# A change to a kernel

A Trainium2 kernel in raw Bass. Each change is traced through the code before it is run; then its result is given, and at the end why.

## The inputs

From the reference program:

~~~python
D_MODEL = 1024
BATCH = 1
SEQ = 1024
DEPTH = 1
CHUNK = 64
N_MEM = 256
RMS_EPS = 1e-6
ATT_HEADS = 16
ATT_KV_HEADS = 2
ATT_HEAD_DIM = 64
ATT_GROUP = ATT_HEADS // ATT_KV_HEADS
ATT_DIM = ATT_HEADS * ATT_HEAD_DIM
KV_DIM = ATT_KV_HEADS * ATT_HEAD_DIM
ATT_WINDOW = 128
WIN_CHUNKS = ATT_WINDOW // CHUNK
BAND = WIN_CHUNKS * CHUNK
NEG_INF = -1e30
RWKV_HEAD = 64
RWKV_HEADS = D_MODEL // RWKV_HEAD
RWKV_DIM = RWKV_HEADS * RWKV_HEAD
LORA_W = 64
LORA_A = 64
LORA_G = 128
RWKV_SHIFT_SIZES = (RWKV_DIM, RWKV_DIM, RWKV_DIM, LORA_W, LORA_A, LORA_G)
RWKV_SHIFT_DIM = 3 * RWKV_DIM + LORA_W + LORA_A + LORA_G
GN_EPS = 64e-5
IN_SIZES = (ATT_DIM, KV_DIM, KV_DIM, RWKV_SHIFT_DIM, D_MODEL, D_MODEL)
D_IN = ATT_DIM + 2 * KV_DIM + RWKV_SHIFT_DIM + 2 * D_MODEL
X_HEADS = 4
X_HEAD_DIM = D_MODEL // X_HEADS
D_FF = 2816
kernel_name = 'hybrid_swa_sinks_rwkv7_macaron_block'
~~~

The reference program's inputs, by name, type and shape:

~~~text
x: float32 [1, 1024, 1024]
mem: float32 [1, 256, 1024]
ffn1_norm: float32 [1, 1024]
ffn1_w_gate: float32 [1, 1024, 2816]
ffn1_w_up: float32 [1, 1024, 2816]
ffn1_w_down: float32 [1, 2816, 1024]
mix_norm: float32 [1, 1024]
w_in: float32 [1, 1024, 6656]
attn_sinks: float32 [1, 16]
rwkv_mu: float32 [1, 3328]
rwkv_w0: float32 [1, 1024]
rwkv_w2: float32 [1, 64, 1024]
rwkv_a0: float32 [1, 1024]
rwkv_a2: float32 [1, 64, 1024]
rwkv_g2: float32 [1, 128, 1024]
rwkv_k_k: float32 [1, 1024]
rwkv_k_a: float32 [1, 1024]
rwkv_r_k: float32 [1, 16, 64]
rwkv_ln_w: float32 [1, 1024]
rwkv_ln_b: float32 [1, 1024]
w_out: float32 [1, 1024, 1024]
cross_norm: float32 [1, 1024]
mem_norm: float32 [1, 1024]
w_cq: float32 [1, 1024, 1024]
w_ckv: float32 [1, 1024, 2048]
w_co: float32 [1, 1024, 1024]
ffn2_norm: float32 [1, 1024]
ffn2_w_gate: float32 [1, 1024, 2816]
ffn2_w_up: float32 [1, 1024, 2816]
ffn2_w_down: float32 [1, 2816, 1024]
final_norm: float32 [1024]
~~~

## The kernel

This version passes the check below. Parts that the changes do not touch are left out, as marked.

~~~python
import concourse.bass as bass
from concourse import mybir
from contextlib import ExitStack
import numpy as np
F32 = mybir.dt.float32
F32R = mybir.dt.float32r
ACT = mybir.ActivationFunctionType
ALU = mybir.AluOpType
AX = mybir.AxisListType
ds = bass.ds
P = 128
SBUF_WORDS = 53200
BASE_WORDS = 10180
D = 1024
KT = D // P
T = 1024
HALF = 512
# ... lines 18 to 20 left out
PAIRS = 8
# ... lines 22 to 33 left out
def constants():
    row, col = np.arange(P)[:, None], np.arange(P)[None, :]
    i, j = row % CH, np.arange(CH)[None, :]
    parts = {"ident": row == col, "stack_ident": i == j, "bd_ones": row // CH == col // CH,
             "ones": np.ones((P, 2)), "dist": np.abs(i + CH - col),
             "neg_slope": -2.0 ** (-8.0 * (2 * np.arange(PAIRS)[None, :] + row // CH + 1) / 16),
# ... lines 40 to 49 left out
    where, at = {}, 0
# ... lines 51 to 54 left out
def build(nc, d, out, x_spill, m_spill, h_spill, a_spill):
    table, where = constants()
    ctx = ExitStack()
    with ctx:
        def sem(name):
            return ctx.enter_context(nc.semaphore(name))
# ... lines 61 to 64 left out
        bank = ctx.enter_context(nc.psum_tensor("bank", [P, 8, 512], F32))
        class Region:
            def __init__(self, at):
                self.at = at
            def __call__(self, *dims):
# ... lines 70 to 78 left out
                elif len(dims) == 3:
# ... lines 80 to 92 left out
        def open_work(scope):
            work[0] = scope.enter_context(nc.sbuf_tensor(f"work{len(opened)}", [P, SBUF_WORDS - BASE], F32))
# ... lines 95 to 238 left out
        def ffn(done, w_gate, w_up, w_down, norm_name):
# ... lines 240 to 247 left out
            def two_parts(name, *dims):
                return [scope.enter_context(nc.sbuf_tensor(f"{name}_{part}{done}", [P, *dims], F32R))
                        for part in ("high", "low")]
            work[0] = scope.enter_context(nc.sbuf_tensor(f"ffn_work{done}", [P, raw_words + 2 * T // 2 + post_words],
# ... lines 252 to 261 left out
            sums = {"one": post[0:2], "two": post[2:4], "three": post[4:6]}
            a_raw = [s_one.rearrange("p a b c -> p (a b c)")[:, i * HALF:(i + 1) * HALF] for i in range(2)]
            panel = [raw[0].rearrange("p a b c -> p (a b c)")[:, i * T:(i + 1) * T] for i in range(4)]
            A_BANK, B_BANK, C_BANK = (0, 1), (2, 3), (4, 5)
# ... lines 266 to 303 left out
            with nc.Block() as block:
                @block.sync
                def _(sp):
# ... lines 307 to 324 left out
                    for g in range(GROUPS):
# ... lines 326 to 330 left out
                        elif g + 2 == GROUPS:
# ... lines 332 to 368 left out
                def _(pe):
                    mm = nc.tensor.matmul
                    nrm.pe(pe)
                    for g in range(GROUPS):
                        for k, name in enumerate(ORDER):
                            q = PRODUCTS * g + k
                            for e in range(2):
# ... lines 376 to 380 left out
                                elif name == A12 and g > 0:
                                    pe.wait_ge(s_added, 6 * (g - 1) + 2)
                                elif name == S1 and g > 0:
                                    pe.wait_ge(s_added, 6 * (g - 1) + 5 + e)
                                elif name in (S2, S3, A22):
                                    pe.wait_ge(s_copied, 6 * g + {S2: 0, S3: 2, A22: 4}[name] + e + 1)
                                elif name == S4:
# ... lines 388 to 391 left out
                                for kt in range(KT // 2):
                                    if g == 0 and e == 0:
                                        pe.wait_ge(s_blow, 4 * k + kt + 1)
                                    for wp, hp in ((0, 0), (0, 1), (1, 0)):
                                        last = mm(bank[:, bk, :], w[wp][:, q % RING, kt, e], h[hp][:, k, kt],
                                                  start=fresh and kt + wp + hp == 0,
                                                  stop=kt == KT // 2 - 1 and wp == 1, skip_group_check=True)
                                last.then_inc(s_prod, 1)
                    for p in range(STEPS):
                        pe.wait_ge(s_low, LAST + p + 1)
                        pe.wait_ge(s_alow, p + 1)
                        for o in range(KT):
# ... lines 404 to 409 left out
                            elif p == NF:
                                pe.wait_ge(s_out, o + 1)
                            for wp, ap in ((0, 0), (0, 1), (1, 0)):
                                last = mm(bank[:, BANK_OF[o], :],
                                          w[wp][:, (LAST + p) % RING].rearrange("p a b c -> p (a b) c")[:, o],
                                          h[ap][:, B11, p % 4], start=p % NF == 0 and wp + ap == 0,
                                          stop=p % NF == NF - 1 and wp == 1)
# ... lines 417 to 421 left out
                def _(act):
# ... lines 423 to 441 left out
                    def round_weights(q):
# ... lines 443 to 447 left out
                        elif name in (S1, S2, S3, S4):
                            act.wait_ge(s_sum, 4 * g + {S1: 1, S3: 2, S2: 3, S4: 4}[name])
                        round_high(q, weight_of(g, name))
                    def round_input(k):
                        for kt in range(KT // 2):
                            if k == B11:
                                act.wait_ge(nrm.done, KT * nrm.n0 + kt + 1)
                            elif k == B21:
                                act.wait_ge(nrm.done, KT * nrm.n0 + 4 + kt + 1)
                            elif k in SUMS_BEFORE:
# ... lines 458 to 473 left out
                    def first_weights(kt):
                        if kt == 4:
                            round_weights(0)
                        elif kt == 6:
# ... lines 478 to 482 left out
                    for k in range(2, PRODUCTS):
# ... lines 484 to 488 left out
                        elif k == 3:
                            round_weights(RING + 1)
                            silu(0, 0)
                        elif k == 4:
# ... lines 493 to 495 left out
                        elif k == 5:
                            round_weights(RING + 3)
                    for g in range(GROUPS):
                        for k in range(PRODUCTS):
                            if g == 0 and k < 4:
                                continue
# ... lines 502 to 511 left out
                            elif k == 4:
                                silu(g, 1)
                            elif k == 6:
# ... lines 515 to 518 left out
                def _(dve):
# ... lines 520 to 530 left out
                    def weight_sum(g, name):
# ... lines 532 to 537 left out
                        elif name == S3:
                            ins = V.tensor_tensor(blk("A21"), blk("A11"), blk("A21"), ALU.subtract)
                        elif name == S2:
# ... lines 541 to 548 left out
                    def add(g, m):
                        first, bk, k = {0: (0, C_BANK, 1), 1: (4, B_BANK, 3), 2: (2, B_BANK, 6)}[m]
                        for e in range(2):
                            dve.wait_ge(s_prod, products_done(PRODUCTS * g + k, e))
                            dve.wait_ge(s_copied, 6 * g + {0: 0, 1: 4, 2: 2}[m] + e + 1)
                            V.tensor_tensor(post[first + e], bank[:, bk[e], :], post[first + e],
# ... lines 555 to 631 left out
        class Space:
            def __init__(self, t, at=0):
                self.t, self.at = t, at
            def __call__(self, *dims):
# ... lines 636 to 641 left out
                elif len(dims) == 3:
                    v = v.rearrange("p (a b c) -> p a b c", a=dims[0], b=dims[1])
                return v
        THREE = ((0, 0), (0, 1), (1, 0))
        PARTS = ("high", "low")
# ... lines 647 to 650 left out
        hA = [scope.enter_context(nc.sbuf_tensor(f"mix_h_{part}", [P, KT, HALF], F32R)) for part in PARTS]
        pw = [scope.enter_context(nc.sbuf_tensor(f"mix_panel_{part}", [P, 2, KT, P], F32R)) for part in PARTS]
# ... lines 653 to 657 left out
        def shared():
            own = ExitStack()
            hB = [own.enter_context(nc.sbuf_tensor(f"mix_h2_{part}", [P, KT, HALF], F32R)) for part in PARTS]
            space = Space(own.enter_context(nc.sbuf_tensor("shared_work", [P, free_words - 2 * KT * HALF], F32)))
            h = [[hA[w], hB[w]] for w in range(2)]
# ... lines 663 to 675 left out
            with nc.Block() as block:
# ... lines 677 to 699 left out
                def _(pool):
                    def subtract_panel(j):
                        pool.wait_ge(s_phigh, j + 1)
                        nc.gpsimd.tensor_tensor(pw[1][:, j % 2], panel[j % 3], pw[0][:, j % 2].bitcast(F32),
# ... lines 704 to 713 left out
                def _(pe):
                    nrm.pe(pe)
                    for j in range(5):
# ... lines 717 to 719 left out
                        for kt in range(KT):
                            if j == 0:
                                nrm.wait(pe, kt)
                            for n in range(2):
                                for wp, hp in THREE:
                                    last = nc.tensor.matmul(bank[:, 2 * (j % 3) + n, :], pw[wp][:, j % 2, kt],
                                                            h[hp][n][:, kt], start=kt + wp + hp == 0,
                                                            stop=kt == KT - 1 and wp == 1)
# ... lines 728 to 737 left out
                def _(act):
                    def round_panel(j):
                        act.wait_ge(s_pan[j % 3], loaded(j))
                        if j >= 2:
                            act.wait_ge(s_ready, j - 1)
                        nc.scalar.activation(pw[0][:, j % 2], panel[j % 3], ACT.Copy).then_inc(s_phigh, 1)
                    def first_panels(kt):
                        if 3 <= kt < 5:
                            round_panel(kt - 3)
                    nrm.act(act, None, first_panels)
                    dst = [kd[:, 0, CH:], kd[:, 1, CH:], vT[:, CH:], raw[:, 0, 1:], raw[:, 1, 1:]]
                    for j in range(5):
                        act.wait_ge(s_ready, j + 1)
                        if j + 2 < 5:
                            round_panel(j + 2)
# ... lines 753 to 781 left out
        def mixer():
# ... lines 783 to 785 left out
            ITER = 2 * PAIRS
            PROJ = ["k", "r", "v", "q", "ga", "gb"]
            NP = len(PROJ)
            UNITS = ITER * NP
# ... lines 790 to 796 left out
            zraw, zsave = a2(3, HALF + 1), a2(3, PAIRS)
# ... lines 798 to 804 left out
            state = a2(PAIRS, 2, CH)
# ... lines 806 to 812 left out
            half = a2(3, PAIRS)
# ... lines 814 to 821 left out
            n_st, z_st, x_st = by_chunk(work[:, 0:HALF]), by_chunk(work[:, HALF:T]), by_chunk(flat(prob_t)[:, 0:HALF])
            pex, pinv = ld, cum
            sems = {}
            def S(name):
                if name not in sems:
                    sems[name] = own.enter_context(nc.semaphore(name))
                return sems[name]
# ... lines 829 to 831 left out
                return m.unsqueeze(1).broadcast_to([m.shape[0], n, m.shape[1]])
            def two(bk):
                return bank[:, bk:bk + 2, :].rearrange("p a (c b) -> p (a c) b", b=P)
            def one(bk):
                return bank[:, bk, :].rearrange("p (c b) -> p c b", b=CH)
# ... lines 837 to 843 stand in the diff
            TERMS = 3 * KT
            def quarter(s):
                return divmod(s - SCORES, 4)
            s_raw = [sem(f"mix_panel_loaded{j}") for j in range(2)]
            s_lora = sem("lora_panels_loaded")
# ... lines 849 to 853 left out
            def col(unit):
                return COLS[PROJ[unit % NP]] + (unit // NP % PAIRS) * P
            with nc.Block() as block:
                @block.sync
                def _(sp):
                    def load(unit):
                        if unit >= UNITS:
                            return
                        if unit >= 2:
                            sp.wait_ge(S("panel_low"), unit - 1)
                        sp.dma_start(raw[unit % 2][:], w_in[:, :, col(unit):col(unit) + P]).then_inc(
                            s_raw[unit % 2], 16)
                    def load_lora(i):
                        at = i % PAIRS * P
# ... lines 868 to 872 left out
                    def write_merged(b):
                        sp.wait_ge(S("merged_ready"), b + 1)
                        at = b % PAIRS * T + b // PAIRS * HALF
                        sp.dma_start(m_spill[:, at:at + HALF], mrg[b % 2][:]).then_inc(s_mw[b % 2], 16)
                    def load_second_half():
                        sp.wait_ge(S("proj_ready"), NP * PAIRS)
                        for kt in range(KT):
                            for w in range(2):
                                sp.dma_start(hA[w][:, kt].bitcast(F32),
# ... lines 882 to 885 left out
                    for unit in range(2, NP + 2):
                        load(unit)
                    for i in range(ITER + 2):
                        if i + 1 < ITER:
                            load(NP * (i + 1) + 2)
                            load_lora(i + 1)
                            for j in range(3, NP + 2):
                                load(NP * (i + 1) + j)
                        if i == PAIRS - 2:
# ... lines 895 to 897 left out
                    for j in range(2):
                        sp.wait_ge(s_mw[j], 16 * PAIRS)
                @block.gpsimd
                def _(pool):
                    G = nc.gpsimd
                    def subtract_panel(unit):
                        if unit < UNITS:
                            pool.wait_ge(S("panel_high"), unit + 1)
                            G.tensor_tensor(pw[1][:, unit % 2], raw[unit % 2], pw[0][:, unit % 2].bitcast(F32),
                                            ALU.subtract).then_inc(S("panel_low"), 1)
                    def next_panel(i, j):
                        if i + 1 < ITER:
                            subtract_panel(NP * (i + 1) + j + 2)
                    def prepare(i):
                        p, live, out = i % PAIRS, i < ITER, i > 1
                        if live:
                            pool.wait_ge(S("proj_stored"), NP * i + 3)
                            if i < PAIRS:
# ... lines 916 to 930 left out
                        next_panel(i, 0)
                        if live:
# ... lines 933 to 938 left out
                        next_panel(i, 1)
                        if live:
                            pool.wait_ge(S("decay_ready"), 2 * i + 1)
                            ends = by_chunk(pin)[:, :, CH - 1:CH]
                            G.tensor_copy(pend[i % 2].unsqueeze(2), ends).then_inc(S("ends_ready"), 1)
                            G.tensor_tensor(ar[i % 2][:, :, 2, :], over_chunks(c("stack_ident")),
                                            ends.broadcast_to([P, NC, CH]), ALU.mult).then_inc(S("ends_ready"), 1)
                        if out:
                            pool.wait_ge(S("var_stored"), i - 1)
# ... lines 948 to 954 stand in the diff
                        G.tensor_tensor(x_st[:], x_st[:], over_chunks(c("join1")), ALU.mult).then_inc(
                            S("x_joined"), 1)
                        pool.wait_ge(S("x_joined"), i + 1)
                        G.tensor_tensor(x_st[:], x_st[:], over_chunks(c("stack_ident")), ALU.add).then_inc(
                            S("x0_ready"), 1)
                    G.memset(zraw[:, :, 0:1], 0.0).then_inc(s_zero, 1)
                    G.memset(minus_half[:], -0.5).then_inc(s_zero, 1)
                    pool.wait_ge(s_zero, 3)
                    for unit in range(NP + 2):
                        subtract_panel(unit)
                    for i in range(ITER + 2):
# ... lines 966 to 971 stand in the diff
                    def heads(out, lhs, rhs, start=True, stop=True):
# ... lines 973 to 991 stand in the diff
                        window = i // PAIRS * NC
                        first = NP * (i + 1)
                        def seen(name, k=1, j=1):
                            pe.wait_ge(S(name), i * k + j)
                        def seen_out(name, k=1, j=1):
                            pe.wait_ge(S(name), (i - 2) * k + j)
                        if live:
                            pe.wait_ge(S("proj_stored"), NP * i + 4)
                            for n in range(NC):
                                at = (window + n) * CH
# ... lines 1002 to 1013 stand in the diff
                            seen_out("state_ready", NC, NC)
                            mm(bank[:, C, :], c("centre"), y_sb[:], start=True, stop=True).then_inc(
                                S("centred"), 1)
                        if live:
                            seen("kk_squared")
                            seen("lora_stored")
                            for m in range(4):
                                last = mm(bank[:, F1, 2 * m:2 * m + 2], t1[:, m * P:(m + 1) * P],
                                          c("bd_ones")[:, ::CH], start=True, stop=True)
                            last.then_inc(S("kk_summed"), 1)
                            mm(bank[:, F0, :], lora[:, 1, :], ugT[:, tok], start=True,
                               stop=True).then_inc(S("lora_ready"), 1)
                        if more:
                            project(first + 1)
                        if out:
                            seen_out("yc_squared")
                            for m in range(4):
                                last = mm(bank[:, Y, 2 * m:2 * m + 2], ysq[:, m * P:(m + 1) * P],
                                          c("bd_ones")[:, ::CH], start=True, stop=True)
                            last.then_inc(S("var_ready"), 1)
                        if more:
                            project(first + 2)
                        if live:
                            seen("kk_spread")
                            for m in range(4):
                                last = nc.tensor.transpose(bank[:, F1, m * P:(m + 1) * P],
# ... lines 1040 to 1042 left out
                            for m in range(NC):
                                last = nc.tensor.transpose(two(F2)[:, m, :], prob[:, m, :], c("ident"))
                            last.then_inc(S("probs_transposed"), 1)
                        if more:
                            project(first + 3)
# ... lines 1048 to 1053 left out
                        if live:
                            seen("prob_t_stored")
                            seen("rk_ready")
                            mm(bank[:, F2, :], c("bd_ones"), t1[:], start=True, stop=True).then_inc(
                                S("bonus_ready"), 1)
                            seen("g_stored")
                            for n in range(NC):
                                for e in range(2):
                                    last = mm(hs(one(F0), e)[:, n, :], v_win[:, window + n, g * CH:(g + 1) * CH],
                                              prob_t[:, n, e * CH:(e + 1) * CH], start=True, stop=True)
# ... lines 1064 to 1070 stand in the diff
                        cur, old = ar[i % 2], ar[b % 2]
                        base_old, before_old, xt_old = base[b % 2], before[b % 2], xt[b % 2]
                        b_old, k_old, v_old = b_tok[b % 2], k_tok[b % 2], v_tok[b % 2]
                        xt_new = xt[i % 2]
                        def seen(name, k=1, j=1):
                            pe.wait_ge(S(name), i * k + j)
# ... lines 1077 to 1080 left out
                        def scores(bk, lhs, q):
                            for n in range(4 * q, 4 * q + 4):
                                for e in range(2):
                                    last = mm(hs(four(bk), e)[:, n % 4, :], hs(lhs, e)[:, n, :], rows(e, n),
                                              start=True, stop=True)
                            return last
                        def by_heads(bk, lhs, rhs, chunks):
                            for m, n in enumerate(chunks):
                                last = heads(one(bk)[:, m, :], lhs(n), rhs(n))
                            return last
                        def to_other(out, lhs, rhs):
                            for e in range(2):
                                last = mm(hs(out, 1 - e), hs(lhs, e), hs(rhs, e), start=True, stop=True)
                            return last
                        def score_slot(s):
                            every = range(NC)
                            if s == 0:
                                seen("rows_ready", 4, 4)
                                seen("oa_ready")
                                for n in every:
                                    heads(one(F0)[:, n, :], cur[:, n, 0, :], b_ch[:, n, :])
                                    last = to_other(one(F3)[:, n, :], cur[:, n, 0, :], b_ch[:, n, :])
                                last.then_inc(S("n_ready"), 1)
                            elif s == 1:
                                scores(F1, b_ch, 0).then_inc(S("b_scores_ready"), 1)
                            elif s == 2:
                                seen("bonus_used")
                                scores(F2, b_ch, 1).then_inc(S("b_scores_ready"), 1)
# ... lines 1109 to 1121 stand in the diff
                                by_heads(F0, lambda n: vm[:, n * CH:(n + 1) * CH], lambda n: c("stack_ident"),
                                         every).then_inc(S("v_tok_ready"), 1)
                            else:
                                seen("base_stored", 2, 1)
                                by_heads(F1, lambda n: k_ch[:, n, :], lambda n: cur[:, n, 2, :],
                                         every).then_inc(S("k_tok_ready"), 1)
                        def level_slot(n, k, beside=None):
                            q = k % 2
                            chunks = range(4 * q, 4 * q + 4)
                            if k < 2:
                                if n == 0:
                                    seen("xt0_ready", 2, q + 1)
                                    if q == 0:
                                        seen("base_stored", 2, 2)
                                    else:
                                        seen("before_stored", 2, 1)
                                else:
                                    seen("xt_added", 10, 2 * n - 1 + q)
                                for m, at in enumerate(chunks):
                                    last = to_other(one(ZB[q])[:, m, :], n_st[:, at, :], xt_new[:, at, :])
                                    if m == 3:
                                        last.then_inc(S("z_ready"), 1)
                                    if beside and m > 0:
                                        chain_step(*beside, m - 1)
                            else:
# ... lines 1147 to 1168 stand in the diff
                                heads(y, v_old[:, n, :], before_old[:, n, CH:P], stop=False)
                            if part in (None, 1):
                                heads(y, state[:, pb, n % 2, :], old[:, n, 1, :], start=False, stop=False)
                                heads(y, sa, base_old[:, n, CH:P], start=False).then_inc(S("y_ready"), 1)
                        def chain_step(n, k, part=None):
                            if k == 0:
                                if part in (None, 0):
                                    seen_back("state_ready", NC, n)
                                    heads(bank[:, C, 0:CH], before_old[:, n, 0:CH], v_old[:, n, :], stop=False)
                                    heads(bank[:, C, 0:CH], old[:, n, 0, :], state[:, pb, n % 2, :],
                                          start=False).then_inc(S("p1_ready"), 1)
                                if n > 0 and part != 0:
                                    outputs(n - 1, part and part - 1)
                            elif k == 1:
                                if part in (None, 0):
                                    seen_back("p1_stored", NC, n + 1)
                                    heads(bank[:, C, CH:2 * CH], xt_old[:, n, :], p1).then_inc(S("sa_ready"), 1)
                            else:
                                if part in (None, 0):
                                    seen_back("sa_stored", NC, n + 1)
                                    heads(bank[:, C, 2 * CH:3 * CH], k_old[:, n, :], v_old[:, n, :], stop=False)
                                if part in (None, 1):
                                    heads(bank[:, C, 2 * CH:3 * CH], b_old[:, n, :], sa, start=False).then_inc(
                                        S("state_sum_ready"), 1)
                        if back:
                            seen_back("xt_added", 10, 10)
                            if i > 1:
                                pe.wait_ge(S("yc_stored"), i - 1)
                                pe.wait_ge(S("merged_ready"), i - 1)
                        for s in range(SLOTS):
# ... lines 1199 to 1209 stand in the diff
                            outputs(NC - 1)
                    pe.wait_ge(s_zero, 3)
                    for unit in range(NP):
                        project(unit)
                    for i in range(ITER + 2):
                        prepare(i)
                        if i <= ITER:
                            solve(i)
                @block.scalar
                def _(act):
                    A = nc.scalar.activation
                    def round_panel(unit):
                        if unit < UNITS:
                            act.wait_ge(s_raw[unit % 2], 16 * (unit // 2 + 1))
                            if unit >= 2:
                                act.wait_ge(S("proj_ready"), unit - 1)
                            A(pw[0][:, unit % 2], raw[unit % 2], ACT.Copy).then_inc(S("panel_high"), 1)
                    def store(unit):
                        i, j = unit // NP, unit % NP
                        src = bank[:, unit % 2, :]
                        act.wait_ge(S("proj_ready"), unit + 1)
                        if j < 3:
                            if i > 0:
                                act.wait_ge(S("mixed"), 3 * i)
                            ins = A(zraw[:, j, 1:1 + HALF], src, ACT.Copy)
                        elif j == 3:
                            if i > 0:
                                act.wait_ge(S("att_scores_ready"), i)
                            ins = A(q_t[:], src, ACT.Copy)
                        else:
                            if i > 0:
                                act.wait_ge(S("oa_ready") if j == 4 else S("g_gated"), i)
                            ins = A((ga_t, gb_t)[j - 4][:], src, ACT.Tanh, scale=0.5)
                        ins.then_inc(S("proj_stored"), 1)
                    def prepare(i):
                        live, out = i < ITER, i > 1
                        p = i % PAIRS
                        def seen(name, k=1, j=1):
                            act.wait_ge(S(name), i * k + j)
                        def seen_out(name, k=1, j=1):
                            act.wait_ge(S(name), (i - 2) * k + j)
                        def next_unit(j):
                            if i + 1 < ITER:
                                store(NP * (i + 1) + j)
                                round_panel(NP * (i + 1) + j + 2)
# ... lines 1255 to 1257 left out
                        if live:
                            seen("lora_ready", 2, 1)
                            A(ld[:], bank[:, F0, :], ACT.Tanh, bias=half[:, 0, p:p + 1],
                              scale=0.5).then_inc(S("decay_tanh"), 1)
                            A(av[:], bank[:, F1, :], ACT.Tanh, bias=half[:, 1, p:p + 1],
# ... lines 1263 to 1274 left out
                        next_unit(0)
                        if live:
# ... lines 1277 to 1283 left out
                        if live:
                            seen("lora_ready", 2, 2)
                            A(g_raw[:], bank[:, F0, :], ACT.Copy, scale=0.5).then_inc(S("g_stored"), 1)
                        next_unit(1)
                        next_unit(2)
                        if live:
                            seen("probs_transposed")
                            A(flat(prob_t), flat(bank[:, F2:F2 + 2, :]), ACT.Copy, scale=0.5).then_inc(
                                S("prob_t_stored"), 1)
                        next_unit(3)
                        if live:
                            seen("bonus_used")
# ... lines 1296 to 1302 stand in the diff
                            act.wait_ge(S(name), i + 1)
                        def seen_back(name, n):
                            act.wait_ge(S(name), b * NC + n + 1)
                        if live:
                            seen("n_ready")
                            A(flat(x_st), bank[:, F3, :], ACT.Copy).then_inc(S("x_copied"), 1)
                        for s in range(SLOTS):
                            if live and s == 3:
                                seen("b_tok_ready")
                                A(flat(b_tok[i % 2]), bank[:, P1, :], ACT.Copy).then_inc(S("b_tok_stored"), 1)
                            elif live and s == 6:
                                seen("v_tok_ready")
                                A(flat(v_tok[i % 2]), bank[:, F0, :], ACT.Copy).then_inc(S("v_tok_stored"), 1)
                            elif live and s == 7:
                                seen("k_tok_ready")
                                A(flat(k_tok[i % 2]), bank[:, F1, :], ACT.Copy).then_inc(S("k_tok_stored"), 1)
                            if back and s >= FIRST_CHAIN:
# ... lines 1320 to 1323 left out
                                elif k == 1:
# ... lines 1325 to 1328 left out
                    round_panel(0)
                    round_panel(1)
                    for unit in range(NP):
                        store(unit)
                        round_panel(unit + 2)
                    for i in range(ITER + 2):
# ... lines 1335 to 1340 stand in the diff
                    steps = [0]
                    def mark(ins):
                        steps[0] += 1
                        ins.then_inc(S("dve_step"), 1)
                        return steps[0]
                    def after(step):
                        dve.wait_ge(S("dve_step"), step)
                    def prepare(i):
                        live, out = i < ITER, i > 1
                        p, b2 = i % PAIRS, i - 2
                        cur = ar[i % 2]
                        def seen(name, k=1, j=1):
                            dve.wait_ge(S(name), i * k + j)
# ... lines 1354 to 1364 left out
                        if live:
# ... lines 1366 to 1368 left out
                            made = mark(V.scalar_tensor_tensor(out=prob[:], in0=two(F2), scalar=0.125,
                                                               in1=over_chunks(alibi), op0=ALU.mult, op1=ALU.add))
                            if i < PAIRS:
# ... lines 1372 to 1399 left out
                            V.tensor_scalar(root_in[:], bank[:, F1, 0:8].rearrange("p (a b) -> p a b", a=4), 1e-24,
# ... lines 1401 to 1416 left out
                            kk_made = mark(V.tensor_tensor(kk[:], bank[:, F1, :], kk[:], ALU.mult))
# ... lines 1418 to 1427 left out
                        if out:
                            if not live:
# ... lines 1430 to 1433 left out
                        if out:
                            pb = b2 % PAIRS
# ... lines 1436 to 1448 left out
                        if live:
# ... lines 1450 to 1452 left out
                            V.scalar_tensor_tensor(out=oa[i % 2][:], in0=ga_t[:], scalar=1.0, in1=bank[:, F0, :],
                                                   op0=ALU.add, op1=ALU.mult).then_inc(S("oa_ready"), 1)
                            dve.wait_ge(S("proj_stored"), NP * i + 6)
# ... lines 1456 to 1459 left out
                            V.tensor_tensor(bonus[i % 2][:], bank[:, F2, :], vm[:], ALU.mult).then_inc(
                                S("bonus_used"), 1)
                    def solve(i):
                        b, live, back = i - 1, i < ITER, 0 < i <= ITER
                        pb = b % PAIRS
                        base_new, before_new, xt_new = base[i % 2], before[i % 2], xt[i % 2]
                        def seen(name, k=1, j=1):
                            dve.wait_ge(S(name), i * k + j)
                        def seen_back(name, k=1, j=1):
                            dve.wait_ge(S(name), b * k + j)
                        def part(t, q):
                            return t[:, 4 * q:4 * q + 4]
                        def store_base(q):
                            seen("b_scores_ready", 2, q + 1)
                            V.tensor_tensor(part(base_new, q), four((F1, F2)[q]), over_chunks(c("base_upto"), 4),
                                            ALU.mult).then_inc(S("base_stored"), 1)
                            seen("base_stored", 2, q + 1)
                            V.tensor_tensor(part(xt_new, q), part(xt_new, q), over_chunks(c("stack_ident"), 4),
                                            ALU.add).then_inc(S("xt0_ready"), 1)
                        def store_before(q):
                            seen("k_scores_ready", 2, q + 1)
                            V.tensor_tensor(part(before_new, q), four((F3, P0)[q]), over_chunks(c("before_upto"), 4),
                                            ALU.mult).then_inc(S("before_stored"), 1)
                        def level_slot(n, k):
                            q = k % 2
                            if k < 2:
                                seen("z_ready", 10, 2 * n + 1 + q)
# ... lines 1487 to 1504 stand in the diff
                                if s == 0:
                                    seen("n_ready")
                                    V.tensor_tensor(n_st[:], one(F0), over_chunks(c("col_before_row")),
                                                    ALU.mult).then_inc(S("n_stored"), 1)
                                elif s in (1, 2):
                                    store_base(s - 1)
                                elif s in (4, 5):
                                    store_before(s - 4)
                                elif s >= SCORES:
                                    level_slot(*quarter(s))
# ... lines 1515 to 1529 left out
                    for i in range(ITER + 2):
                        prepare(i)
                        if i <= ITER:
# ... lines 1533 to 1581 left out
        def cross():
# ... lines 1583 to 1585 left out
            work[0] = scope.enter_context(nc.sbuf_tensor("cross_work", [P, f32_words], F32))
            def two_parts(name, *dims):
                return [scope.enter_context(nc.sbuf_tensor(f"{name}_{part}", [P, *dims], F32R))
                        for part in ("high", "low")]
            src = two_parts("source", KT, T)
            pw = two_parts("panel", 2, KT, P)
# ... lines 1592 to 1611 left out
            s_whigh, s_wlow, s_ready = sem("panel_high"), sem("panel_low"), sem("panel_products_ready")
# ... lines 1613 to 1618 left out
            def round_high(act, slot, k, pair):
# ... lines 1620 to 1622 left out
                nc.scalar.activation(pw[0][:, slot], raw[slot][:], ACT.Copy).then_inc(s_whigh, 1)
            def subtract_low(pool, slot, k):
                pool.wait_ge(s_whigh, k + 1)
                nc.gpsimd.tensor_tensor(pw[1][:, slot], raw[slot][:], pw[0][:, slot].bitcast(F32),
# ... lines 1627 to 1634 left out
            THREE = ((0, 0), (0, 1), (1, 0))
# ... lines 1636 to 1711 left out
            def project(done, w):
                k0 = 16 * done
                with nc.Block() as block:
# ... lines 1715 to 1740 left out
                    def _(pe):
                        for o in range(KT):
# ... lines 1743 to 1745 left out
                            for kt in range(KT):
                                if o == 0:
                                    pe.wait_ge(s_slow, KT * done + kt + 1)
                                for n in range(2):
                                    for wp, hp in THREE:
                                        last = nc.tensor.matmul(bank[:, 2 * (o % 4) + n, :], pw[wp][:, o % 2, kt],
                                                                src[hp][:, kt, n * HALF:(n + 1) * HALF],
                                                                start=kt + wp + hp == 0,
                                                                stop=kt == KT - 1 and wp == 1)
# ... lines 1755 to 1768 left out
            project(0, w_out)
# ... lines 1770 to 1774 left out
            with nc.Block() as block:
# ... lines 1776 to 1785 left out
                def _(pe):
                    mm = nc.tensor.matmul
                    def project_q(i, t, first):
                        pe.wait_ge(s_wlow, i * 2 + (KT + t + 1))
                        for kt in range(KT):
                            if first:
                                nx.wait(pe, kt if t == 0 else KT - 1)
                            for n in range(2):
                                for wp, hp in THREE:
                                    last = mm(bank[:, 4 + 2 * t + n, :], pw[wp][:, t, kt],
                                              src[hp][:, kt, n * HALF:(n + 1) * HALF], start=kt + wp + hp == 0,
                                              stop=kt == KT - 1 and wp == 1)
                        last.then_inc(s_ready, 1)
                    def head(i, last_head):
                        pe.wait_ge(s_qs, i * 2 + 2)
                        for t in range(8):
                            for k in range(2):
                                last = mm(bank[:, t // 2, (t % 2) * NMEM:(t % 2 + 1) * NMEM],
# ... lines 1804 to 1820 left out
                        for t in range(2):
                            for n in range(2):
                                for m in range(MT):
                                    last = mm(bank[:, 4 + 2 * t + n, :], vh[:, m, t * P:(t + 1) * P],
# ... lines 1825 to 1875 left out
                def _(dve):
# ... lines 1877 to 1879 left out
                    with dve.Fori(0, XH) as i:
                        step = [0]
                        def link(ins):
                            step[0] += 1
                            ins.then_inc(s_step, 1)
                            dve.wait_ge(s_step, i * 3 + step[0])
# ... lines 1886 to 1900 left out
            project(1, w_co)
# ... lines 1902 to 1939 left out
~~~

## The check

Each version is built for the chip and then run in the instruction-level simulator with its race detector on. The run must end, and the outputs must be finite and agree with the reference within bounds. A version can fail by a data race, a semaphore race, a deadlock, NaN or inf, wrong values, a read of memory that it has not written, or a refusal by the build. The simulator fills memory that was never written with NaN and refuses most reads of bytes that still belong to an earlier tile.

## Change 1, to the kernel above

~~~diff
--- before.py
+++ after.py
@@ -837,7 +837,7 @@
             def four(bk):
                 return bank[:, bk, :].rearrange("p (c b) -> p c b", b=P)
             P0, P1, F0, F1, F2, F3, C, Y = range(8)
-            ZB, TB, XB = (F2, F3), (P0, P1), (F0, F1)
+            ZB, TXB = (F2, F3), (F0, F1)
             SCORES, FIRST_CHAIN = 8, 4
             SLOTS = SCORES + 4 * len(LEVELS)
             assert SLOTS == FIRST_CHAIN + 3 * NC
@@ -948,7 +948,7 @@
                             G.tensor_tensor(root[:], root_in[:], minus_half[:], ALU.pow).then_inc(
                                 S("var_rooted"), 1)
                         next_panel(i, 2)
-                        for j in range(3, NP):
+                        for j in range(3, NP - 1):
                             next_panel(i, j)
                     def solve(i):
                         pool.wait_ge(S("x_copied"), i + 1)
@@ -966,6 +966,7 @@
                         prepare(i)
                         if i < ITER:
                             solve(i)
+                        next_panel(i, NP - 1)
                 @block.tensor
                 def _(pe):
                     mm = nc.tensor.matmul
@@ -973,19 +974,19 @@
                         for e in range(2):
                             last = mm(hs(out, e), hs(lhs, e), hs(rhs, e), start=start, stop=stop)
                         return last
-                    def project(unit):
-                        if unit >= UNITS:
-                            return
-                        pe.wait_ge(S("panel_low"), unit + 1)
-                        if unit >= 2:
-                            pe.wait_ge(S("proj_stored"), unit - 1)
-                        for kt in range(KT):
-                            if unit == NP * PAIRS:
+                    def project(unit, first=0, end=TERMS):
+                        if first == 0:
+                            pe.wait_ge(S("panel_low"), unit + 1)
+                            if unit >= 2:
+                                pe.wait_ge(S("proj_stored"), unit - 1)
+                        for term in range(first, end):
+                            kt, (wp, hp) = term // 3, THREE[term % 3]
+                            if unit == NP * PAIRS and term % 3 == 0:
                                 pe.wait_ge(s_half[kt], 32)
-                            for wp, hp in THREE:
-                                last = mm(bank[:, unit % 2, :], pw[wp][:, unit % 2, kt], hA[hp][:, kt],
-                                          start=kt + wp + hp == 0, stop=kt == KT - 1 and wp == 1)
-                        last.then_inc(S("proj_ready"), 1)
+                            last = mm(bank[:, unit % 2, :], pw[wp][:, unit % 2, kt], hA[hp][:, kt],
+                                      start=term == 0, stop=term == TERMS - 1)
+                        if end == TERMS:
+                            last.then_inc(S("proj_ready"), 1)
                     def prepare(i):
                         live, out, more = i < ITER, i > 1, i + 1 < ITER
                         p, g, tok = i % PAIRS, i % PAIRS // 4, slice(i // PAIRS * HALF, (i // PAIRS + 1) * HALF)
@@ -1002,12 +1003,12 @@
                                 last = heads(two(F2)[:, n, :], q_t[:, n * CH:(n + 1) * CH], kd[:, g, at:at + P])
                             last.then_inc(S("att_scores_ready"), 1)
                             pe.wait_ge(s_lora, 48 * i + 48)
+                            if i > 0:
+                                pe.wait_ge(S("xt_added"), 10 * i)
                             mm(bank[:, F0, :], lora[0:CH, 0, :], uT[0:CH, tok], start=True, stop=True)
                             mm(bank[:, F1, :], lora[CH:P, 0, :], uT[CH:P, tok], start=True,
                                stop=True).then_inc(S("lora_ready"), 1)
                         if more:
-                            if i > 0:
-                                pe.wait_ge(S("xt_added"), 10 * i)
                             project(first)
                         if out:
                             seen_out("y_stored")
@@ -1064,7 +1065,6 @@
                             last.then_inc(S("att_out_ready"), 1)
                         if more:
                             project(first + 4)
-                            project(first + 5)
                     def solve(i):
                         b, live, back = i - 1, i < ITER, 0 < i <= ITER
                         pb = b % PAIRS
@@ -1109,13 +1109,15 @@
                             elif s == 3:
                                 seen("ends_ready", 2, 2)
                                 if i + 1 < ITER:
-                                    pe.wait_ge(S("proj_stored"), NP * (i + 2))
+                                    pe.wait_ge(S("proj_stored"), NP * (i + 1) + 4)
                                 by_heads(P1, lambda n: b_ch[:, n, :], lambda n: cur[:, n, 2, :],
                                          every).then_inc(S("b_tok_ready"), 1)
                             elif s == 4:
                                 seen("x_copied")
                                 scores(F3, k_ch, 0).then_inc(S("k_scores_ready"), 1)
                             elif s == 5:
+                                if i + 1 < ITER:
+                                    pe.wait_ge(S("proj_stored"), NP * (i + 1) + 5)
                                 scores(P0, k_ch, 1).then_inc(S("k_scores_ready"), 1)
                             elif s == 6:
                                 seen("n_stored")
@@ -1147,22 +1149,14 @@
                                 seen("z_stored", 10, 2 * n + 1 + q)
                                 if n == 0:
                                     seen("x0_ready")
-                                    if q == 0:
-                                        seen("before_stored", 2, 2)
-                                        seen("v_tok_stored")
-                                    else:
-                                        seen("b_tok_stored")
-                                        seen("k_tok_stored")
+                                    seen("k_tok_stored" if q else "v_tok_stored")
                                 else:
                                     seen("x_added", 8, 2 * n - 1 + q)
                                 for m, at in enumerate(chunks):
-                                    grown = to_other(one(TB[q])[:, m, :], x_st[:, at, :], z_st[:, at, :])
-                                    if m == 3:
-                                        grown.then_inc(S("xt_grown"), 1)
+                                    last = to_other(one(TXB[q])[:, m, :], x_st[:, at, :], z_st[:, at, :])
                                     if n < 4:
-                                        last = heads(one(XB[q])[:, m, :], z_st[:, at, :], x_st[:, at, :])
-                                if n < 4:
-                                    last.then_inc(S("x_grown"), 1)
+                                        last = heads(one(TXB[q])[:, 4 + m, :], z_st[:, at, :], x_st[:, at, :])
+                                last.then_inc(S("grown"), 1)
                         def outputs(n, part=None):
                             y = one(Y)[:, n, :]
                             if part in (None, 0):
@@ -1199,11 +1193,16 @@
                             step = divmod(s - FIRST_CHAIN, 3) if back and s >= FIRST_CHAIN else None
                             if live and s < SCORES:
                                 score_slot(s)
-                            elif live and quarter(s)[1] < 2:
-                                level_slot(*quarter(s), beside=step)
-                                continue
                             elif live:
-                                level_slot(*quarter(s))
+                                beside = step if quarter(s)[1] < 2 else None
+                                level_slot(*quarter(s), beside=beside)
+                                if i + 1 < ITER:
+                                    if s == SCORES:
+                                        seen("b_tok_stored")
+                                    at = [(s - SCORES + j) * TERMS // (SLOTS - SCORES) for j in range(2)]
+                                    project(NP * (i + 2) - 1, *at)
+                                if beside:
+                                    continue
                             if step:
                                 chain_step(*step)
                         if back:
@@ -1296,7 +1295,6 @@
                             A(bonus[i % 2][:], bonus[i % 2][:], ACT.Identity, bias=par_of("ln_b", p),
                               scale=1.0).then_inc(S("bonus_ready_ln"), 1)
                         next_unit(4)
-                        next_unit(5)
                     def solve(i):
                         b, live, back = i - 1, i < ITER, 0 < i <= ITER
                         def seen(name):
@@ -1335,6 +1333,9 @@
                         prepare(i)
                         if i <= ITER:
                             solve(i)
+                        if i + 1 < ITER:
+                            store(NP * (i + 2) - 1)
+                            round_panel(NP * (i + 2) + 1)
                 @block.vector
                 def _(dve):
                     V = nc.vector
@@ -1487,18 +1488,17 @@
                                 V.tensor_tensor(part(z_st, q), one(ZB[q])[:, 0:4], over_chunks(c(f"join{LEVELS[n]}T"), 4),
                                                 ALU.mult).then_inc(S("z_stored"), 1)
                             else:
-                                seen("xt_grown", 10, 2 * n + 1 + q)
+                                seen("grown", 10, 2 * n + 1 + q)
                                 if n > 0:
                                     seen("xt_added", 10, 2 * n - 1 + q)
                                 else:
                                     seen("xt0_ready", 2, q + 1)
-                                V.tensor_tensor(part(xt_new, q), one(TB[q])[:, 0:4], part(xt_new, q),
+                                V.tensor_tensor(part(xt_new, q), one(TXB[q])[:, 0:4], part(xt_new, q),
                                                 ALU.add).then_inc(S("xt_added"), 1)
                                 if n < 4:
-                                    seen("x_grown", 8, 2 * n + 1 + q)
                                     if n > 0:
                                         seen("x_added", 8, 2 * n - 1 + q)
-                                    V.tensor_tensor(part(x_st, q), one(XB[q])[:, 0:4], part(x_st, q),
+                                    V.tensor_tensor(part(x_st, q), one(TXB[q])[:, 4:8], part(x_st, q),
                                                     ALU.add).then_inc(S("x_added"), 1)
                         for s in range(SLOTS):
                             if live:
~~~

### Trace

1. Hunks in order.
- H1: `TB`, `XB` become `TXB = (F0, F1)`, banks 2 and 3; levels leave P0, P1.
- H2, H3 (Pool): `next_panel(i, 5)` moves from `prepare` to after `solve(i)`; `panel_high`, `panel_low`.
- H4 (PE): `project` takes a term range; `proj_ready` on the last term.
- H5: the `xt_added` wait moves before the lora matmuls into F0, F1.
- H6: `project(first + 5)` leaves `prepare`.
- H7: slot 3 (P1) waits `proj_stored >= 6i+10`; slot 5 (P0) waits `6i+11`.
- H8: levels write both halves of `TXB[q]`; `grown` replaces `xt_grown`, `x_grown`; two waits leave.
- H9: unit 6i+11 is projected in pieces over slots 8 to 27, into P1.
- H10, H11 (ACT): its `store` and `round_panel(6i+13)` move after `solve(i)`.
- H12 (DVE): reads `TXB[q]` at 0:4 and 4:8 after `grown`.

2. Constants. NP = 6, UNITS = 96, TERMS = 24. `window = i // PAIRS * NC` with 512 tokens and CHUNK 64 gives NC = 8, SLOTS = 4 + 24 = 28, five levels, agreeing with the stride 10. `at = [(s-8+j)*24//20]`: s=8 gives (0,1), s=12 gives (4,6), s=27 gives (22,24). No range is empty, each term runs once, `first == 0` only at s=8, `end == TERMS` only at s=27. The `unit >= UNITS` guard is gone; the calls in `prepare` and `solve` stand under `more` or `i + 1 < ITER`, the largest being i=14, unit 95. Unit 48 is 6·8+0, still whole, so the `s_half` waits keep one per kt.

3. Is the counter order kept? PE projects 6i+6..6i+10 in `prepare(i)`, then 6i+11 in `solve(i)`. ACT stores and rounds in the same ascending order; Pool subtracts 6i+8..6i+12, then 6i+13. Each semaphore has one producer, so counts still name units. `grown` has ten increments per i, at 10i+2n+1+q, as DVE waits.

4. P1, i=0. Slot 3 writes b_tok after `proj_stored >= 10`: unit 9, the last odd unit, is stored. ACT copies b_tok; `if s == SCORES: seen("b_tok_stored")` precedes term 0 of unit 11. After `proj_ready = 12`, `store(11)` reads P1. The next writer, unit 13, waits `proj_stored >= 12`. At i=15, ACT and PE: unit 95's store is met by `prepare(15)` waiting `NP*i+4` = 94 only. Does slot 3 of `solve(15)` overwrite P1 before store(95) raises 96? DVE `prepare(15)` waits `proj_stored >= NP*i + 6` = 96 before the `bonus_used` instruction, and slot 2 has `seen("bonus_used")`. Slot 3 follows it. Ordered.

5. P0. Slot 5 waits 6i+11, the store of unit 6i+10. At i=15 the value 96 of step 4 covers unit 94. The next writer is `project(first)` in `prepare(i+1)`, which lost its own `xt_added` wait; DVE's `store_before(1)` read of P0 must be over. The moved wait `xt_added >= 10*(i+1)` stands earlier in the same PE stream under `live`, and `more` implies `live`. That increment comes from a DVE instruction after `store_before(1)` on a queue that the Trainium skill, "PSUM — Partial Sum Buffer", calls strict FIFO, with the `z_stored` → `grown` chain between them. `xt0_ready`-level writes to F3 still keep `seen("before_stored", 2, 1)`. P0 is not touched inside the levels any more, so `before_stored(2,2)` has no bank left to guard there.

6. Does the open group in P1 lose its written-bits? That page states that a group's first matmul clears bits only in its own bank. Between slots 8 and 27 matmuls go to F2, F3, F0, F1, C, Y. None writes P1. In `TXB[q]` every matmul is `start=True, stop=True` on its own columns: xt at 0:256, x at 256:512 of 512; nothing accumulates. Whether the builder objects to an interleaved group without `skip_group_check`: the Trainium skill does not say; `outputs(n-1, 0)` already leaves a Y group open across other banks.

7. F0, F1 in the levels. Slot n=0, q=0 waits `v_tok_stored` (ACT read of F0), q=1 waits `k_tok_stored` (F1). For n=1..4 PE waits `x_added >= 8i+2n-1+q`, DVE's second read at level n-1. The xt half is read by the DVE instruction just before it; PE slot k<2 of level n also waits `xt_added >= 10i+2n-1+q`. Both reads are waited on. `grown` sits on the last matmul of the slot, and matmuls complete in order, so DVE never reads the bank during a write. At n=4 only the xt half is written and read. The lora matmuls of `prepare(i+1)` wait `xt_added >= 10(i+1)`, the n=4, q=1 read, which itself covers q=0.

8. `x_st`/`z_st` overwrites. DVE adds into `x_st` after `grown`, which now follows both matmuls that read it; the dropped `x_grown` is subsumed. The scores into F2 at the start of `prepare(i+1)` precede `xt_added`, as before.

9. Weights. `pw` slot 1 holds unit 6i+11 throughout the levels; `round_panel(6i+13)` waits `proj_ready >= 6i+12`, and Pool's write of the low part waits `panel_high`. `hA` reload waits `proj_ready >= 48`, unit 47, now at slot 27 of `solve(6)`. `gb_t` overwrite still waits `g_gated`.

10. Deadlock, PE at s=8, i=0: `panel_low >= 12`, `proj_stored >= 10`. Pool subtracts unit 11 at j=3 and unit 12 at j=4 in `prepare(0)`; `round_panel(12)` follows store(10), needing `proj_ready = 11` from PE `prepare(0)`. Pool then runs `solve(0)` and gives `x0_ready`, and only afterwards waits `panel_high >= 14`, which ACT gives after slot 27. No cycle. ACT's `solve(i)` needs only PE slots; its `store` needs slot 27.

11. Deadlock through SP. Trip i loads units 6i+8, lora(i+1), 6i+9..6i+13; load(6i+13) waits `panel_low >= 6i+12`, given in `prepare(i)`. Trip i+1 opens with load(6i+14), waiting 6i+13, then load(6i+15), waiting 6i+14, now given after `solve(i)`. At i=6 `load_second_half` waits `proj_ready >= 48`, so SP stands until the end of `solve(6)`. Does `solve(6)` need SP? Its PE waits `merged_ready >= 5`, made in `prepare(6)` for b=4, which reuses `mrg[0]` after the write of b=2. The `write_merged` call is in lines 895 to 897, left out; earlier trips precede the block in any case. Unit 47 was loaded in trip 5, and units 48, 49 in trip 6 before the block. Unit 50 and lora(8) load in trip 7, needed by ACT and PE in `prepare(7)` and later. PE `prepare(7)` reaches unit 48 after `s_half`, which needs nothing further.

12. Tail. Pool `next_panel(i, 5)` at i=14 is unit 97, skipped by `unit < UNITS`; i≥15 is skipped by its guard. ACT `round_panel(97)` is skipped likewise. `if beside: continue` skips only a step already issued; with i=0 `step` is None.

13. Weighing. No printed line gives an unordered access, a miscount or a cycle. The riskiest new access is the split projection into P1 over the b_tok copy, closed by `seen("b_tok_stored")` at `s == SCORES`; next is the lora write into F0/F1, closed by the moved `xt_added` wait. The forecast is a pass.

Verdict before the run: it passes the check (chance of passing: 80 in 100).

### Result

The version failed with a data race.

~~~text
PsumBankConflict: PSUM bank conflict (core 0): PE WRITE(bank) and the earlier PE WRITE(bank) both use PSUM bank 2, partitions 0-31, and nothing orders them: the earlier instruction is PE instruction #3704 and engine PE is only synchronized with PE instructions through #3692. PSUM collision: two Tensor Engine matmuls from different row tiles (stationary operands at SBUF partitions 64 and 0, tiling mode 64x64) write the same PSUM bank quadrant (partitions 0-63 and 0-63) without ordering. The PE array runs different row tiles of one tiling mode concurrently; on trn2 this is NRT error 1004 (PSUM_COLLISION) at 4 or more fp32 columns per matmul and silently wrong sums at 1-2 columns.
Prior Instruction I-7482 :  PE Matmult out=[dt.float32@bank_set+1024:[[4096, 64], [1, 64]]] in=[dt.float32@arena_set+656068:[[10180, 64], [1, 64]], dt.float32@arena_set+656580:[[10180, 64], [1, 64]]] start_tensor_calc=True stop_tensor_calc=True tile_size=(64, 64) tile_position=(64, 0) 
Current Instruction I-7483 :  PE Matmult out=[dt.float32@bank_set+1280:[[4096, 64], [1, 64]]] in=[dt.float32@arena_set+5060:[[10180, 64], [1, 64]], dt.float32@arena_set+4548:[[10180, 64], [1, 64]]] start_tensor_calc=True stop_tensor_calc=True tile_size=(64, 64) tile_position=(0, 0) 
~~~

## Trying a fix

The message names two matmuls, both into bank 2, which is `F0`, partitions 0-63. I-7482 writes at +1024, column 0: `to_other` with e=1, lhs at partition 64. I-7483 writes at +1280, column 256: `heads` with e=0, lhs at partition 0. The change's `TXB[q]` puts xt and x products in one bank; `TB` and `XB` kept them apart. Disjoint columns and one PE queue do not order two row tiles. `F1` has the same slip for q=1. A repair must give the two patterns separate banks, while P0 and P1 stay free. `ZB[q]` uses half a bank, is also written by `to_other`, and is already guarded by `z_stored` and the next level's `xt_added`. So xt goes to its columns 256:512, and the end wait must precede the attention scores in `F2`, `F3`.

~~~diff
--- before.py
+++ after.py
@@ -838,5 +838,5 @@
                 return bank[:, bk, :].rearrange("p (c b) -> p c b", b=P)
             P0, P1, F0, F1, F2, F3, C, Y = range(8)
-            ZB, TXB = (F2, F3), (F0, F1)
+            ZB, XB = (F2, F3), (F0, F1)
             SCORES, FIRST_CHAIN = 8, 4
             SLOTS = SCORES + 4 * len(LEVELS)
@@ -999,4 +999,6 @@
                         if live:
                             pe.wait_ge(S("proj_stored"), NP * i + 4)
+                            if i > 0:
+                                pe.wait_ge(S("xt_added"), 10 * i)
                             for n in range(NC):
                                 at = (window + n) * CH
@@ -1004,6 +1006,4 @@
                             last.then_inc(S("att_scores_ready"), 1)
                             pe.wait_ge(s_lora, 48 * i + 48)
-                            if i > 0:
-                                pe.wait_ge(S("xt_added"), 10 * i)
                             mm(bank[:, F0, :], lora[0:CH, 0, :], uT[0:CH, tok], start=True, stop=True)
                             mm(bank[:, F1, :], lora[CH:P, 0, :], uT[CH:P, tok], start=True,
@@ -1154,7 +1154,7 @@
                                     seen("x_added", 8, 2 * n - 1 + q)
                                 for m, at in enumerate(chunks):
-                                    last = to_other(one(TXB[q])[:, m, :], x_st[:, at, :], z_st[:, at, :])
+                                    last = to_other(one(ZB[q])[:, 4 + m, :], x_st[:, at, :], z_st[:, at, :])
                                     if n < 4:
-                                        last = heads(one(TXB[q])[:, 4 + m, :], z_st[:, at, :], x_st[:, at, :])
+                                        last = heads(one(XB[q])[:, m, :], z_st[:, at, :], x_st[:, at, :])
                                 last.then_inc(S("grown"), 1)
                         def outputs(n, part=None):
@@ -1494,10 +1494,10 @@
                                 else:
                                     seen("xt0_ready", 2, q + 1)
-                                V.tensor_tensor(part(xt_new, q), one(TXB[q])[:, 0:4], part(xt_new, q),
+                                V.tensor_tensor(part(xt_new, q), one(ZB[q])[:, 4:8], part(xt_new, q),
                                                 ALU.add).then_inc(S("xt_added"), 1)
                                 if n < 4:
                                     if n > 0:
                                         seen("x_added", 8, 2 * n - 1 + q)
-                                    V.tensor_tensor(part(x_st, q), one(TXB[q])[:, 4:8], part(x_st, q),
+                                    V.tensor_tensor(part(x_st, q), one(XB[q])[:, 0:4], part(x_st, q),
                                                     ALU.add).then_inc(S("x_added"), 1)
                         for s in range(SLOTS):
~~~

Each level bank now sees one pairing of row tile and output half: `to_other` in `ZB`, `heads` in `XB`. Reads of xt end before the next z write by `xt_added`, and before the attention scores by the moved wait; `x_added` at n=4 covers `F0`, `F1` before the lora matmuls. No count changes, and the moved wait asks only for DVE work already fed. The remaining risk is P0, whose `before_stored` wait is gone, covered by later DVE increments, and the split projection, untested so far. Chance of passing: 84 in 100.

The patched version passed the check.

The run confirms that separate banks for the two helpers end the conflict and the check found no second fault; the patched version was not run on a chip. The patch cures the fault and keeps `P0` and `P1` free. It gives up an overlap: the attention scores of `prepare(i + 1)` now wait for the last `xt_added`, which the xt reads of `F2` and `F3` require. No run tested that moved wait alone. Separate banks were not the only possible repair, as "must" above says: a semaphore wait between the two row tiles' writes would order them too.

## Why change 1 failed

The rule is in the Trainium skill, "PSUM — Partial Sum Buffer": different row tiles of one tiling mode must not write one bank × quadrant without synchronization. A chip would be harmed: that page reports error 1004 from 4 fp32 columns per matmul, and these write 64.

Before the change the same back-to-back calls were protected by separate banks: `TB` in P0/P1, `XB` in F0/F1.

The trace in hindsight. Step 6 visited the lines and closed them: "In `TXB[q]` every matmul is `start=True, stop=True` on its own columns: xt at 0:256, x at 256:512 of 512; nothing accumulates." It tested written-bits and columns only. Step 7 added "matmuls complete in order", which covers the DVE read but does not stop two row tiles from running at once.

No step expanded `to_other` and `heads` by e, although the PSUM page cited in step 5 names this collision. Slot 0 of `score_slot` keeps the two helpers apart, in F0 and F3.

Step 8's remark that the scores into F2 precede `xt_added` holds for the failing version. It became a point to mend once xt moved to F2 and F3, and the patched version moves the wait ahead of those scores.

Step 11 has a miscount: "Unit 47 was loaded in trip 5". Trip 6 loads units 44 to 49; the load still precedes `load_second_half`, so the conclusion stands. Step 13's "No printed line gives an unordered access" is false for these two calls, and the trace named no fault.

To carry over. When a change moves the outputs of row-tiled matmuls into one PSUM bank, list for each pair with no wait between them the start partition of the operands and the output partitions. Different row tiles of one tiling mode writing the same bank × quadrant need separate banks, or a wait or an explicit drain between them, even on disjoint columns.
